# A change to a kernel

A Trainium2 kernel in raw Bass. Each change is traced through the code before it is run; then its result is given, and at the end why.

## The inputs

From the reference program:

~~~python
D_MODEL = 1024
BATCH = 1
SEQ = 1024
DEPTH = 1
MIX_WIDTH = D_MODEL
RWKV_WIDTH = MIX_WIDTH // 2
RWKV_HEAD_DIM = 64
RWKV_HEADS = RWKV_WIDTH // RWKV_HEAD_DIM
RWKV_DECAY_LORA = 64
RWKV_AAA_LORA = 64
RWKV_GATE_LORA = 128
RWKV_GN_EPS = 64e-5
GLA_WIDTH = MIX_WIDTH - RWKV_WIDTH
GLA_HEADS = 4
GLA_DV = GLA_WIDTH // GLA_HEADS
GLA_DK = GLA_DV // 2
GLA_KEY_WIDTH = GLA_HEADS * GLA_DK
GLA_GATE_LORA = 16
GLA_GATE_TEMP = 16.0
GLA_CHUNK = 64
CONV_WIDTH = 3
PLE_DIM = 256
D_FF = -(-8 * D_MODEL // (3 * 256)) * 256
NORM_EPS = 1e-6
RWKV_SPLITS = (RWKV_WIDTH, 2 * RWKV_WIDTH, 3 * RWKV_WIDTH,
               3 * RWKV_WIDTH + 2 * RWKV_DECAY_LORA,
               3 * RWKV_WIDTH + 2 * RWKV_DECAY_LORA + RWKV_AAA_LORA)
RWKV_IN_WIDTH = RWKV_SPLITS[-1] + RWKV_GATE_LORA
GLA_SPLITS = (2 * GLA_KEY_WIDTH + GLA_WIDTH, 2 * GLA_KEY_WIDTH + 2 * GLA_WIDTH)
GLA_IN_WIDTH = GLA_SPLITS[-1] + 2 * GLA_GATE_LORA
IN_WIDTH = RWKV_IN_WIDTH + GLA_IN_WIDTH
GRID_W = 64
def setup_inputs(seed=0):
    out = dict(first_inputs(seed))
    for name, value in second_inputs(seed + 1).items():
        if name != "x":
            out[name + "_2"] = value
    return out
def setup_inputs(seed=0):
    import zlib
    import numpy as np
    out = dict(_drawn_inputs(seed))
    spreads = {}
    factors = {'rwkv_ln_b': 5.857,
     'gla_a_up': 3.0,
     'ple_gate_b': 8.0,
     'ctx_2': 6.264,
     'c_ctx_2': 3.003,
     'b_ada_2': 3.407,
     'norm1_g_2': 8.0,
     'norm2_g_2': 22.074,
     'dw_bias_2': 36.919,
     'conv_ln_g_2': 51.803,
     'conv_ln_b_2': 47.371,
     'rpb_2': 25.1,
     'final_g_2': 21.769}
    for name, (base, spread) in spreads.items():
        noise = np.random.default_rng([zlib.crc32(name.encode()), seed]).standard_normal(out[name].shape)
        drawn = base * np.exp(spread * noise) if base else spread * noise
        out[name] = __import__('jax').numpy.asarray(drawn.astype(out[name].dtype))
    for name, factor in factors.items():
        out[name] = (out[name] * factor).astype(out[name].dtype)
    return out
~~~

## The kernel

This version passes the check below. Parts that the changes do not touch are left out, as marked.

~~~python
import math
from contextlib import ExitStack
import numpy as np
import concourse.bass as bass
from concourse import mybir
F32 = mybir.dt.float32
F32R = mybir.dt.float32r
ALU = mybir.AluOpType
ACTF = mybir.ActivationFunctionType
AX = mybir.AxisListType
PART = 128
TOK = 1024
# ... lines 13 to 21 left out
NSUB = 16
# ... lines 23 to 37 left out
def constants():
# ... lines 39 to 66 left out
    c["gram_mask"] = np.tile(m.reshape(CH, -1), (2, 1))
# ... lines 68 to 76 left out
    c["eye16"] = np.tile(np.eye(16, dtype=f).reshape(1, 1, 256), (32, 2, 1)).reshape(32, 512)
# ... lines 78 to 99 left out
    def one(self, *name):
        self.n += 1
        if name:
            self.at[name] = self.n
        return self.sem, self.step
# ... lines 105 to 113 left out
class Engine(Count):
    def __init__(self, nc, name, eng):
        super().__init__(nc, name, 1)
        self.queue, self.e, self.seen = eng, Mute(), {}
    def wait_ge(self, *marks):
        for counter, n in marks:
            if counter.real and n > self.seen.get(counter, 0):
                self.seen[counter] = n
                self.e.wait_ge(counter.sem, n * counter.step)
# ... lines 123 to 132 left out
def rep(ap, n):
    return ap.unsqueeze(1).to_broadcast([ap.shape[0], n] + list(ap.shape[1:]))
def rep_mid(ap, n):
    return ap.unsqueeze(2).to_broadcast([ap.shape[0], ap.shape[1], n, ap.shape[2]])
def rep_last(ap, n):
    return ap.to_broadcast([ap.shape[0], ap.shape[1], n])
H01 = [slice(0, 64), slice(64, 128)]
class Columns:
    def __init__(self):
        self.rows, self.at, self.n = [], {}, 0
    def add(self, name, ap2d):
        self.at[name] = self.n
        r = 0
        while r < ap2d.shape[0]:
            k = min(ap2d.shape[0] - r, PART - self.n % PART)
            self.rows.append((self.n, k, ap2d[r:r + k, :]))
            self.n += k
            r += k
class Kernel:
    def __init__(self, nc, ins, out):
        self.nc, self.i, self.out = nc, ins, out
        self.counters = []
        self.pe = self.engine("pe", nc.tensor)
        self.act = self.engine("act", nc.scalar)
        self.dve = self.engine("dve", nc.vector)
        self.pool = self.engine("pool", nc.gpsimd)
        self.sp = self.engine("sp", nc.sync)
        self.engines = (self.pe, self.act, self.dve, self.pool, self.sp)
        self.t_misc, self.t_h, self.t_st, self.t_in = (self.transfer(n) for n in ("t_misc", "t_h", "t_st", "t_in"))
        self.t_n, self.t_z, self.t_keep = (self.transfer(n) for n in ("t_n", "t_z", "t_keep"))
        self.t_k, self.t_r = ([self.transfer(f"{n}{k}") for k in range(8)] for n in ("t_k", "t_r"))
# ... lines 164 to 169 stand in the diff
        self.t_d = [self.transfer(f"t_d{n}") for n in range(2)]
        self.t_out = [self.transfer(f"t_out{n}") for n in range(2)]
        self.ps = nc.alloc_psum_tensor("ps", [PART, 8, HALF], F32)
        self.room, self.made, self.also = 0, 0, {}
        self.dram = {}
        for n, shape in (("h", (NBLK, PART, D)), ("rows", (4, D)), ("la", (NBLK, PART, 512)), ("sg", (2, NBLK + 1, PART, RW)), ("lo", (3, PART, TOK)),
                         ("nd", (2, LANES, PART, CH)), ("zd", (2, 8, 4, 2, 2, 16, 16)), ("v", (PART, 4, TOK)), ("y_gla", (PART, 4, TOK)),
                         ("rpb", (HEADS, RPB_R, GRID, PART))):
            self.dram[n] = nc.dram_tensor(f"{n}_dram", shape, F32, kind="Internal").ap()
    def engine(self, name, queue):
        e = Engine(self.nc, name, queue)
        self.counters.append(e)
        return e
    def transfer(self, name):
        t = Count(self.nc, name, 16)
        self.counters.append(t)
        return t
    def sb(self, name, shape, dt=F32):
        n = 4
        for s in shape[1:]:
            n *= s
        self.made += 1
        t = self.nc.alloc_sbuf_tensor_at(f"{name}_{self.made}", shape, dt, offset=self.base + self.room)
        self.room += -(-n // 32) * 32
        assert self.base + self.room <= self.nc.sbuf_usable_end, (name, self.room)
        return t
    def meet(self, me, name, *more):
# ... lines 197 to 221 left out
        i, sb = self.i, self.sb
# ... lines 223 to 250 left out
    def plan_block1(self):
        sb = self.sb
# ... lines 253 to 294 left out
        self.room = r6
        self.gsum_raw = sb("gsum_raw", [PART, 2 * GSLOT * CH])
        self.room = r2 + 4 * 4 * TOK
        self.g_E = [sb("g_E", [PART, 4, GSLOT, CH]) for k in range(2)]
        self.room = r3 + 75 * TOK + TOK // 2
        self.g_o = sb("g_o", [PART, 4, TOK])
        self.room = r3 + 17 * TOK * 4 + 256
        self.rp = sb("b_rp", [HEADS * RPB_R, PART])
        self.room = r3 + 64 * TOK - 4 * TOK
        self.g_tmp = sb("g_tmp", [PART, 2, TOK])
        self.room = r2
        self.rkv = sb("r_rkv", [PART, 12, TOK])
        r4 = self.room
        put = self.put
        self.rw = [[put(112 + 4 * k, "rwr", [PART, D]) for k in range(3)], [put(124 + 4 * k, "rwh", [PART, D], F32R) for k in range(2)],
                   [put(112 + 4 * k, "rwl", [PART, D], F32R) for k in range(3)]]
        self.r_zp = [put(132 + 4.03125 * k, "r_zp", [PART, TOK + 2]) for k in range(2)]
        self.r_sh = [put(140.0625, "r_sh", [PART, TOK]), put(196, "r_sh", [PART, TOK])]
        self.r_alo, self.r_aup = put(144.0625, "r_alo", [CH, TOK]), put(148.0625, "r_aup", [CH, RW])
        self.r_hsel, self.r_omka, self.eye = put(151, "r_hsel", [PART, 2]), put(151.0625, "r_omka", [PART, 4]), put(150.5, "eye", [PART, CH])
        self.bb, self.kk = put(152, "r_bb", [PART, 4, TOK]), put(168, "r_kk", [PART, 4, TOK])
        self.r_wlo, self.r_sglo, self.r_inv = put(152, "r_wlo", [PART, TOK]), put(160, "r_sglo", [PART, TOK]), put(164, "r_inv", [PART, TOK])
        self.r_w0, self.r_sg, self.r_wup = put(96, "r_w0", [PART, 2, RW]), [put(100 + 4 * k, "r_sg", [PART, 2, RW]) for k in range(2)], put(108, "r_wup", [PART, RW])
        self.r_kw = [put(100 + 4 * k, "r_wide", [PART, TOK]) for k in range(2)]
        self.r_t = [put(at, "r_t", [PART, TOK]) for at in (96, 108, 96, 196)]
        self.mod_rows = put(148.0625, "mod_rows", [DC, 4 * PART])
        self.VT = put(96, "s_VT", [PART, NSUB, 4, CH])
        self.room = self.r0 + 112 * 1024
# ... lines 323 to 329 stand in the diff
        self.room = self.r0 + 150 * 1024 + 800
        self.F, self.last = [sb("s_F", [PART, LANES, 1]) for k in range(3)], sb("s_last", [PART, LANES, 1])
        self.room = self.r0 + 32 * 1024
        self.AR, self.MM = ([sb(n, [PART, LANES, 2, CH]) for k in range(3)] for n in ("s_AR", "s_MM"))
        self.ZZ = [sb("s_ZZ", [PART, 4, 2, 2, CH]) for k in range(2)]
        self.room = self.r0 + 184 * 1024
        self.BKT, self.ZZ2, self.Z16 = [sb("s_BKT", [PART, LANES, 2, CH]) for k in range(3)], sb("s_ZZ2", [PART, LANES, 2, CH]), sb("s_Z16", [32, 2, 2, 16, 16])
        self.room = self.r0 + 16 * 1024
        self.NM, self.BK = [sb("s_NM", [PART, LANES, 2, CH]) for k in range(3)], sb("s_BK", [PART, LANES, 2, CH])
        self.r_sglo2, self.r_gup, self.r_hones = put(116, "r_sglo", [PART, TOK]), put(120, "r_gup", [PART, RW]), put(122, "r_hones", [PART, PART])
        self.r_hsel2, self.r_v = put(122.5, "r_hsel", [PART, 2]), put(168, "r_v", [PART, 4, TOK])
        self.r_sq, self.r_wide = [put(at, "r_sq", [PART, TOK]) for at in (124, 128)], [put(at, "r_wide", [PART, TOK]) for at in (112, 136)]
    def split_ring(self, name):
        return [[self.sb(name + part, [PART, D], F32 if part == "r" else F32R) for k in range(2)] for part in "rhl"]
    def put(self, kb, name, shape, dt=F32):
        self.room = self.r0 + int(1024 * kb)
        return self.sb(name, shape, dt)
    def plan_tail(self):
        put, wide, rows = self.put, [PART, DC, TOK], [PART, NBLK, D]
        hf, row = [PART, DC, HALF], [PART, D]
        self.o_w, self.o_wh, self.ys = put(32, "o_w", [PART, DC, D]), put(140, "o_wh", [PART, DC, D], F32R), put(172, "ys_h", wide, F32R)
        self.o_wl, self.ys_l = put(32, "o_wl", [PART, DC, D], F32R), put(0, "ys_l", wide, F32R)
        self.H = put(64, "H", rows)
        self.hn = [(put(96, "hn_h0", hf, F32R), put(112, "hn_l0", hf, F32R)), (put(32, "hn_h1", hf, F32R), put(48, "hn_l1", hf, F32R))]
        self.n_post, self.hs, self.n_pre = put(128, "n_post", row), put(132, "hs", row), put(136, "n_pre", row)
        self.hs4 = [put(188 + 4 * t, "hs4", row) for t in range(4)]
        self.fsum, self.act_g, self.act_h = put(0, "fsum", rows), put(128, "act_g", [PART, TOK]), put(132, "act_h", [PART, TOK])
        self.f1 = self.mlp_tiles(2, uw=156, uh=140, ul=156, dw=172, dl=172, dh=180, hh=188, hl=196)
# ... lines 358 to 473 left out
        sp, w = self.sp, blocks[j]
# ... lines 475 to 480 left out
        sp, w = self.sp, blocks[j]
# ... lines 482 to 503 left out
    def split_low(self, eng, tag, ring, blocks, j):
        n = blocks[j].shape[0] // PART * blocks[j].shape[1]
        eng.wait_ge(self.act[tag, "wh", j])
        if j >= 2:
            eng.wait_ge(self.pe[tag, j - 2])
        eng.e.tensor_tensor(ring[2][j % 2][:, 0:n], ring[0][j % 2][:, 0:n], ring[1][j % 2][:, 0:n].bitcast(F32), ALU.subtract) \
            .then_inc(*eng.one(tag, "wl", j))
# ... lines 511 to 571 left out
    def setup_sp(self):
        sp = self.sp
        sp.e.dma_start(self.ident[:], self.i["k_ident"]).then_inc(*self.t_misc.one("ident"))
        sp.wait_ge(self.dve["zeroed"])
        for at, k, src in self.columns.rows:
            sp.e.dma_start(self.rows[at % PART:at % PART + k, at // PART, 0:src.shape[1]], src).then_inc(*self.t_misc.one("rows"))
        self.meet(sp, "setup")
    def setup_pe(self):
        pe = self.pe
        pe.wait_ge(self.t_misc["rows"])
# ... lines 582 to 632 left out
    def gla_in_sp(self):
        sp, i, blocks = self.sp, self.i, self.gla_blocks()
# ... lines 635 to 641 left out
        for d in range(2):
            sp.e.dma_start(self.g_aup[16 * d:16 * d + 16, 256 * d:256 * d + 256], i["gla_a_up"][0, d]).then_inc(*self.t_misc.one())
            sp.e.dma_start(self.g_ab[:, 256 * d:256 * d + 256], i["gla_a_b"][0, d:d + 1, :].to_broadcast([PART, 256])) \
                .then_inc(*self.t_misc.one("g_ab"))
# ... lines 646 to 652 left out
        sp.e.dma_start(self.dram["rpb"].rearrange("h r q c -> (h r) q c"), rep(self.rp[:], GRID)).then_inc(*self.t_h.one("rpb"))
# ... lines 654 to 656 left out
        sp.e.dma_start(self.dram["la"].rearrange("n p c -> p n c"), self.g_la[:]).then_inc(*self.t_misc.one("la"))
        self.meet(sp, "gla_in", self.t_misc["la"], self.t_h["rpb"])
    def gla_in_pe(self):
        pe, blocks = self.pe, self.gla_blocks()
        def decays(t):
            pe.wait_ge(self.dve["alo"], self.t_misc["g_ab"], self.act["x_inv"])
# ... lines 663 to 666 left out
        after = {(j, 1): (lambda t=j - 2: decays(t)) for j in range(2, 6)}
        after[0, 1] = lambda: self.over_pe("x", NBLK, self.x_w[0][:].rearrange("p a b -> p (a b)"))
# ... lines 669 to 674 left out
    def gla_in_act(self):
# ... lines 676 to 685 left out
        act.e.activation(two(self.g_inv[:]), self.ps[:, 6:8, :], ACTF.Copy).then_inc(*act.one("x_inv"))
        act.wait_ge(act["cc"])
        hs = (slice(0, NBLK // 2), slice(NBLK // 2, NBLK))
        for j in range(13):
# ... lines 690 to 698 left out
            if j == 4:
                act.c.activation(self.g_qkv[:, 0:2, :], self.g_qkv[:, 0:2, :], ACTF.Copy, scale=CH ** -0.5).then_inc(*act.one())
# ... lines 701 to 711 left out
    def gla_in_dve(self):
# ... lines 713 to 726 left out
        for j in range(13):
# ... lines 728 to 734 left out
            to = self.g_alo[:] if j == 0 else z[:, 1:TOK + 1] if j < 9 else o[:]
            dve.c.tensor_tensor(two(to), self.bank2(j, rows), two(self.g_inv[0:rows]), ALU.mult).then_inc(*dve.one("g_read", j))
# ... lines 737 to 746 left out
            for t in (2 * j - 4, 2 * j - 3) if 2 <= j < 6 else ():
                dve.wait_ge(self.pe["g_la", t], self.t_misc["g_ab"])
# ... lines 749 to 761 left out
    def gla_scan_sp(self):
        sp, i, la = self.sp, self.i, self.dram["la"]
        sp.e.dma_start(self.g_eye[:], i["k_stack_eye"]).then_inc(*self.t_misc.one())
        sp.e.dma_start(self.gsum_raw[:], i["k_gsum"]).then_inc(*self.t_misc.one())
        sp.e.dma_start(self.gmask[:].rearrange("p a c -> p (a c)"), i["k_gla_mask"]).then_inc(*self.t_misc.one("gmask"))
# ... lines 767 to 797 left out
    def gla_scan_pe(self):
# ... lines 799 to 807 left out
        pe.wait_ge(act["gsum"], act["g_VT", 3], dve["g_VT", 7], self.t_misc["gmask"])
# ... lines 809 to 862 left out
    def gla_scan_act(self):
        pe, act, dve, ps = self.pe, self.act, self.dve, self.ps
        L = [slice(0, 2), slice(2, 4)]
        self.gla_high_act(0)
        act.wait_ge(self.t_misc["gmask"])
        self.part_act(self.gsum[:].rearrange("p a c -> p (a c)"), self.gsum_raw[:], "gsum")
        for b in range(4):
            act.wait_ge(pe["g_VT", b])
            act.e.activation(self.g_VT[:, 2 * b:2 * b + 2].rearrange("p c l v -> p (c l v)"), ps[:, b, :], ACTF.Copy).then_inc(*act.one("g_VT", b))
# ... lines 872 to 879 left out
        def keys(n, d):
            act.wait_ge(pe["g_sc", n, d])
            act.e.activation(self.g_KeT[n % 2][:, L[d]], ps[:, 2 + 2 * d:4 + 2 * d, 448:512], ACTF.Copy).then_inc(*act.one("g_KeT", n, d))
        for u in range(-2, NSUB):
            n, g = u + 1, u + 2
            if 0 <= u < NSUB - 1:
                act.wait_ge(dve["g_S", u - 1])
                for l in range(4):
                    last = (CH - 1, 0)[l // 2]
                    act.e.activation(self.g_S[(u + 1) % 2][:, l, :], self.g_S[u % 2][:, l, :], ACTF.Copy,
# ... lines 890 to 896 left out
            if 0 <= u < NBLK:
                act.wait_ge(pe["g_oo", u])
                for d in range(2):
                    act.e.activation(self.gla_out_of(u, d), self.gla_made(d), ACTF.Copy).then_inc(*act.one("g_o", u))
# ... lines 901 to 909 left out
    def gla_scan_dve(self):
        pe, act, dve, ps = self.pe, self.act, self.dve, self.ps
        L = [slice(0, 2), slice(2, 4)]
# ... lines 913 to 916 left out
        dve.wait_ge(act["gsum"], self.t_misc["gmask"])
        def scores(n, d):
            SM, P = self.g_SM[d], self.g_P[n % 2][:, L[d]]
            last = (CH - 1, 0)[d]
            dve.wait_ge(act["g_KeT", n, d])
            dve.c.tensor_tensor(SM[:], ps[:, 2 + 2 * d:4 + 2 * d, 0:GLEV * CH + 1], rep(self.gmask[:, d], 2), ALU.mult).then_inc(*dve.one("g_sm", n, d))
# ... lines 923 to 927 left out
        for u in range(-2, NSUB):
# ... lines 929 to 933 left out
            for d in range(2) if g < NSUB else ():
                W, E = self.gla_tokens(g, d), self.g_E[g % 2][:, L[d]]
                dve.wait_ge(act["g_E", g, 1, d])
                dve.e.tensor_tensor(self.g_Kb[g % 2][:, L[d]], rep_mid(self.g_qkv[:, 2:4, W], GLEV + 1), E[:, :, 0:GLEV + 1], ALU.mult).then_inc(*dve.one())
                if u >= 0:
                    dve.wait_ge(pe["g_oo", u])
                dve.e.tensor_tensor(self.g_Qs[g % 2][:, L[d]], rep_mid(self.g_qkv[:, 0:2, W], GLEV + 1), E[:, :, 1:GSLOT], ALU.mult).then_inc(*dve.one("g_Qs", g, d))
            if 0 <= u < NSUB - 1:
                S = self.g_S[(u + 1) % 2][:].rearrange("p (d l) v -> p d (l v)", d=2)
# ... lines 943 to 996 left out
    def rwkv_in_sp(self):
        sp, i, blocks, sg = self.sp, self.i, self.rwkv_blocks(), self.dram["sg"]
# ... lines 999 to 1002 left out
        for dst, src in ((self.r_hsel[:], i["k_head_sel"]), (self.r_aup[:], i["rwkv_a_up"][0]), (self.eye[:], i["k_stack_eye"])):
            sp.e.dma_start(dst, src).then_inc(*self.t_misc.one())
        for d in range(2):
            sp.e.dma_start(self.r_wup[CH * d:CH * d + CH, :], i["rwkv_w_up"][0, d]).then_inc(*self.t_misc.one())
            sp.e.dma_start(self.r_w0[:, d, :], i["rwkv_w0"][0, d:d + 1, :].to_broadcast([PART, RW])).then_inc(*self.t_misc.one("r_small"))
# ... lines 1008 to 1026 left out
        for t, n in ((self.tri[:].rearrange("p a b -> p (a b)"), i["k_tri"]), (self.gram_mask[:].rearrange("p a b c -> p (a b c)"), i["k_gram_mask"]),
                     (self.lev_mask[:].rearrange("p a b c -> p (a b c)"), i["k_lev_mask"][:, 4 * 2 * CH:])):
            sp.e.dma_start(t, n).then_inc(*self.t_misc.one())
# ... lines 1030 to 1032 left out
        sp.e.dma_start(self.eye16[:].rearrange("p d b c -> p (d b c)"), i["k_eye16"]).then_inc(*self.t_misc.one("r_const"))
# ... lines 1034 to 1037 left out
    def rwkv_job_pe(self, kind, n):
        pe, act, dve, ps = self.pe, self.act, self.dve, self.ps
        if kind == "sg":
            pe.wait_ge(self.t_misc["r_small"], act["r_wlo"], dve["sg", n - 1] if n else act["xr_inv"])
# ... lines 1042 to 1066 left out
    def rwkv_in_pe(self):
        blocks, after = self.rwkv_blocks(), {}
# ... lines 1069 to 1080 left out
        self.pe.wait_ge(self.t_misc["r_const"], self.act["av", 3])
# ... lines 1082 to 1088 left out
    def rwkv_job_act(self, kind, n):
# ... lines 1090 to 1105 left out
        elif kind == "VT":
# ... lines 1107 to 1109 left out
            act.e.activation(self.VT[:, :, n, :], self.ps[:, 6:8, :].rearrange("p b (t c) -> p (b t) c", c=CH), ACTF.Copy).then_inc(*act.one("VT", n))
    def rwkv_in_act(self):
        act, dve, blocks = self.act, self.dve, self.rwkv_blocks()
        act.wait_ge(self.pe["xr", "over"])
        act.e.activation(two(self.r_inv[:]), self.ps[:, 6:8, :], ACTF.Copy).then_inc(*act.one("xr_inv"))
# ... lines 1115 to 1191 left out
            dve.c.scalar_tensor_tensor(out=s[0:rows], in0=s[0:rows], scalar=0.5, in1=z[0:rows, 1:TOK + 1], op0=ALU.mult, op1=ALU.subtract) \
                .then_inc(*dve.one())
            if j >= 11:
                dve.wait_ge(self.pe["VT", j - 11], self.t_k[j - 11]["v", j - 11])
            dve.c.scalar_tensor_tensor(out=dst, in0=s[0:rows], scalar=mu, in1=z[0:rows, 1:TOK + 1], op0=ALU.mult, op1=ALU.add) \
                .then_inc(*dve.one("r_sh", j))
            if j in (4, 6, 7, 9, 11, 12, 14):
                self.ada_bias_dve(4 + (4, 6, 7, 9, 11, 12, 14).index(j))
            if (j + 1, 0) in self.RJOBS:
                self.rwkv_job_dve(*self.RJOBS[j + 1, 0])
            if j == 10:
                self.scaled_keys_dve(2)
            if 11 <= j < 14:
                self.scaled_kk_dve(j - 11)
        self.scaled_keys_dve(3)
        self.scaled_kk_dve(3)
        self.ada_bias_dve(11)
        self.ada_gain_dve()
        dve.wait_ge(self.pe["mod_rows"])
        dve.e.tensor_copy(self.mod_rows[:], self.ps[0:DC, 5, :]).then_inc(*dve.one("mod_rows"))
        self.meet(dve, "rwkv_in")
    def rwkv_zero_pool(self):
        pool = self.pool
        pool.wait_ge(self.pe["r", 14])
        for x in (self.ZZ[0][:], self.ZZ[1][:], self.B[:, 0:4, :]):
            pool.e.memset(x, 0.0).then_inc(*pool.one())
    def blocks_there(self, eng, counter, n, ks):
# ... lines 1219 to 1225 stand in the diff
        if n >= 2:
            eng.wait_ge(self.pe["l4", n - 2, 1], self.dve["zz", n - 2, 1])
        for k in ks:
            eng.e.dma_start(self.ZZ[n % 2][16 * k:16 * k + 16, :, :, :, 16 * (k % 4):16 * (k % 4) + 16].rearrange("i x d w c -> i (x d w) c"),
                            zd[n % 2, k].rearrange("x d w i c -> i (x d w) c")).then_inc(*counter.one("in", n))
    def rwkv_scan_sp(self):
        sp, sg, pe, dve = self.sp, self.dram["sg"], self.pe, self.dve
        nd, zd = self.dram["nd"], self.dram["zd"]
# ... lines 1234 to 1255 stand in the diff
                         (self.r_sglo2[:], self.dram["lo"][2])):
            sp.e.dma_start(dst, src).then_inc(*self.t_misc.one("ro"))
        sp.e.dma_start(self.r_v[:], self.dram["v"]).then_inc(*self.t_keep.one("v_back"))
        self.meet(sp, "rwkv_scan", self.t_misc["ro"], self.t_keep["v_back"])
    def hb(self, d, b, at=0):
        return self.ps[:, 4 * d + b, at:at + 256].rearrange("p (l t) -> p l t", t=CH)
    def fb(self, d, b):
        return self.ps[:, 4 * d + b, :].rearrange("p (l t) -> p l t", t=PART)
    def heads_pe(self, d, b, wide, at, terms, *name):
        pe = self.pe
        for x in range(4):
            for H in H01:
                for n, (lhsT, rhs) in enumerate(terms):
                    r, at_x = rhs(4 * d + x, H), x * wide + at
                    mm = pe.e.matmul(self.ps[H, 4 * d + b, at_x:at_x + r.shape[-1]], lhsT(4 * d + x, H), r, start=(n == 0), stop=(n == len(terms) - 1))
        mm.then_inc(*pe.one(*name))
    def cum_pe(self, t):
        pe = self.pe
        pe.wait_ge(self.t_in["sig", t])
        for d in range(2):
            for x in range(4):
                mm = pe.e.matmul(self.ps[:, 4 * d + 3, blk(x)], self.sig[:, d, blk(x)], self.tri[:, d, :], start=True, stop=True)
            mm.then_inc(*pe.one("cum", t, d))
    def right_sides_pe(self, u):
        pe, act, dve = self.pe, self.act, self.dve
        tok = [w[0] // CH for w in self.gla_where(u // 2, u % 2)]
        S, AR, MM = self.S[u % 2], self.AR[u % 3], self.MM[u % 3]
        for d in range(2):
            pe.wait_ge(dve["scaled", u, d], self.pool["zero"])
            if u:
                pe.wait_ge(act["U", u - 1, d], self.yes(u - 1)["y", u - 1, d])
            self.heads_pe(d, 2, CH, 0, ((lambda l, H: MM[H, l, 0, :], lambda l, H: self.VT[H, tok[l // 4], l % 4, :]),
# ... lines 1288 to 1290 left out
    def rwkv_scan_pe(self):
        pe, act, dve, ps = self.pe, self.act, self.dve, self.ps
        for u in range(-2, NSUB):
            n, m = u + 2, u + 1
            sums = u % 2 == 0 and (u + 4) // 2 < NBLK
            if u >= 0:
                tok = [w[0] // CH for w in self.gla_where(u // 2, u % 2)]
                S, XT, AR, BKT, MM, NM = self.S[u % 2], self.XT[u % 2], self.AR[u % 3], self.BKT[u % 3], self.MM[u % 3], self.NM[u % 3]
                v = lambda l, H: self.VT[H, tok[l // 4], l % 4, :]
            if n < NSUB:
                AR_n = self.AR[n % 3]
                for w, name in ((0, "gb"), (1, "gk")):
# ... lines 1303 to 1313 left out
            if u == NSUB - 1:
                pe.wait_ge(self.t_misc["ro"])
# ... lines 1316 to 1327 left out
            if u >= 0:
                for d in range(2):
                    self.heads_pe(d, 2, CH, 0, ((lambda l, H: S[H, l, :], lambda l, H: AR[H, l, 1, :]), (v, lambda l, H: MM[H, l, 1, :]),
                                                (lambda l, H: self.U[H, l, :], lambda l, H: NM[H, l, 1, :])), "yy", u, d)
            if n < NSUB:
                for d in range(2):
                    pe.wait_ge(dve["nm", n, d])
# ... lines 1335 to 1345 left out
            if 0 <= m < NSUB:
                NM_m, ZZ, ZZ2 = self.NM[m % 3], self.ZZ[m % 2], self.ZZ2
                pe.wait_ge(self.t_z["in", m], self.t_zb["in", m])
# ... lines 1349 to 1371 left out
    def exps_act(self, t):
        act, pe, dve, ps = self.act, self.pe, self.dve, self.ps
        L = [slice(0, 4), slice(4, 8)]
        for d in range(2):
            cum = ps[:, 4 * d + 3, :].rearrange("p (l s t) -> p l s t", l=4, s=2)
            inc, edge, end = (slice(1, CH + 1), slice(0, CH))[d], (slice(0, 1), slice(CH, CH + 1))[d], (slice(CH - 1, CH), slice(0, 1))[d]
            act.wait_ge(pe["cum", t, d])
            if t:
                act.wait_ge(dve["pr", 2 * t - 1])
            act.e.activation(self.Eb[:, L[d], :, inc], cum, ACTF.Exp).then_inc(*act.one())
            act.e.activation(self.Eb[:, L[d], :, edge], cum[:, :, :, end], ACTF.Exp, scale=-1.0).then_inc(*act.one())
            act.e.activation(self.En[:, L[d]], cum, ACTF.Exp, scale=-1.0).then_inc(*act.one("Ei", t, d))
    def rwkv_scan_act(self):
        pe, act, dve, ps = self.pe, self.act, self.dve, self.ps
        L = [slice(0, 4), slice(4, 8)]
        for u in range(-2, NSUB):
            if u >= 0:
                for d in range(2):
                    act.wait_ge(pe["rh", u, d])
                    act.e.activation(self.Rn[:, L[d]], self.hb(d, 2), ACTF.Copy, scale=-1.0).then_inc(*act.one("Rn", u, d))
                for d in range(2):
                    act.wait_ge(pe["uu", u, d])
                    act.e.activation(self.U[:, L[d]], self.hb(d, 2, 256), ACTF.Copy).then_inc(*act.one("U", u, d))
            if 0 <= u < NSUB // 2:
                for d in range(2):
                    tok = self.gla_where(u // 2, u % 2)[d][0]
                    act.wait_ge(pe["yy", u, d])
                    act.e.activation(self.B[:, 0:4, tok:tok + CH], self.hb(d, 2), ACTF.Copy).then_inc(*act.one("y", u, d))
            if u + 2 < NSUB:
                for d in range(2):
# ... lines 1402 to 1407 stand in the diff
    def rwkv_scan_pool(self):
# ... lines 1409 to 1429 stand in the diff
            p, q, k = 15 - s, s, 15 - s
            zn, nn = 512, 256
            part = self.tmp16[:, 0:2 * k * (s + 1)].rearrange("p (d i c) -> p d i c", d=2, i=k)
            rows = both(Z, zn + (q + 1) * 16, p, [[16, k], [1, s + 1]])
            pivot = both(Z, zn + q * 16, p * 16 + p, [[0, k], [1, s + 1]])
            col = both(N, nn + (q + 1) * 16 + q, p, [[16, k], [0, s + 1]])
            dve.c.tensor_tensor(part, col, pivot, ALU.mult).then_inc(*dve.one())
            dve.c.tensor_tensor(rows, rows, part, ALU.subtract).then_inc(*dve.one())
        if end == 15:
            dve.c.tensor_copy(self.Z16[:, :, 0], self.Z16[:, :, 1].rearrange("p d i c -> p d c i")).then_inc(*dve.one("x16", n))
    def rwkv_scan_dve(self):
        pe, act, dve, ps = self.pe, self.act, self.dve, self.ps
        L = [slice(0, 4), slice(4, 8)]
        rkv = self.rkv
        dve.e.memset(self.last[:], 1.0).then_inc(*dve.one())
        dve.wait_ge(self.t_misc["r_const"])
        for d in range(2):
            dve.at["scaled", 0, d] = dve.n
        def both(x, y):
            return bass.AP(tensor=x.tensor, offset=x.offset, ap=[x.ap[0], [y.offset - x.offset, 2]] + list(x.ap[1:]))
        def products(n):
            t, AR, BK, F = n // 2, self.AR[n % 3], self.BK, self.F[n % 3]
            (tok, s), (tok_b, s_b) = self.gla_where(t, n % 2)
            W, W_b = slice(tok, tok + CH), slice(tok_b, tok_b + CH)
            def decays(at, at_b):
                return both(self.Eb[:, L[0], s, at:at + CH], self.Eb[:, L[1], s_b, at_b:at_b + CH])
            def lanes(x):
                return x.rearrange("p (d x) t -> p d x t", d=2)
            Ei, Ex, En = decays(1, 0), decays(0, 1), both(self.En[:, L[0], s], self.En[:, L[1], s_b])
            end = both(self.Eb[:, L[0], s, CH:CH + 1], self.Eb[:, L[1], s_b, 0:1])
            dve.wait_ge(act["Ei", t, 0], act["Ei", t, 1])
            if n >= 3:
                dve.wait_ge(pe["yy", n - 3, 1])
            if n:
                dve.wait_ge(pe["tr", n - 1, 1])
            dve.c.tensor_tensor(lanes(F[:]), lanes(self.last[:]), end, ALU.mult).then_inc(*dve.one())
            dve.e.tensor_tensor(lanes(AR[:, :, 0]), both(self.kk[:, :, W], self.kk[:, :, W_b]), Ex, ALU.mult).then_inc(*dve.one())
            dve.e.tensor_tensor(lanes(BK[:, :, 0]), both(self.bb[:, :, W], self.bb[:, :, W_b]), En, ALU.mult).then_inc(*dve.one())
# ... lines 1468 to 1474 stand in the diff
                S, Sn = self.S[u % 2], self.S[(u + 1) % 2]
                for d in range(2):
# ... lines 1477 to 1487 stand in the diff
                    dve.e.tensor_tensor(Sn[:, L[d]], Sn[:, L[d]], rep_last(self.F[m % 3][:, L[d]], CH), ALU.mult).then_inc(*dve.one("scaled", m, d))
            if u >= NSUB // 2:
                for d in range(2):
                    tok = self.gla_where(u // 2, u % 2)[d][0]
                    yv = self.B[:, 0:4, tok:tok + CH]
                    dve.wait_ge(pe["yy", u, d], act["y", NSUB - 1 - u, 1 - d])
                    dve.e.tensor_tensor(yv, yv, self.hb(d, 2), ALU.add).then_inc(*dve.one("y", u, d))
            if u == NSUB - 2:
                for c in range(4):
                    self.rwkv_rk_dve(c)
            if u + 3 < NSUB:
                products(u + 3)
            if 0 <= m < NSUB:
                for d in range(2):
                    dve.wait_ge(pe["p4", m, d])
                    dve.e.tensor_tensor(self.T[:, L[d]], self.hb(d, 0), rep(self.lev_mask[:, 0, d], 4), ALU.mult).then_inc(*dve.one("t4", m, d))
            if 0 <= m < NSUB:
                for d in range(2):
                    dve.wait_ge(pe["l4", m, d])
                    dve.e.tensor_tensor(self.ZZ2[:, L[d]], self.ZZ[m % 2][:, :, d],
                                        self.fb(d, 1).rearrange("p l (w c) -> p l w c", w=2), ALU.subtract).then_inc(*dve.one("zz", m, d))
# ... lines 1509 to 1522 stand in the diff
        sp.e.dma_start(self.B[:, 4:8, :], self.dram["y_gla"]).then_inc(*self.t_in.one("y_gla_back"))
        self.chunks_sp("o", self.o_w, "w_out")
        sp.wait_ge(self.pe["ro_sums", 3])
        self.row_sp(self.n_post, self.i["norm_mix_post"], self.t_b[0], "n_post")
        sp.wait_ge(self.pe["ro_bonus", 3])
        for t in range(NBLK):
            sp.e.dma_start(self.H[:, t, :], self.i["x"].rearrange("b (n p) c -> n p (b c)", p=PART)[t]).then_inc(*self.t_r[t].one("x", t))
        self.meet(sp, "rwkv_out", self.t_in["y_gla_back"])
    def chunks_sp(self, tag, dst, name, *free):
        self.sp.wait_ge(*free)
        for k in range(DC):
            self.sp.e.dma_start(dst[:, k, :], self.i[name][0][blk(k), :]).then_inc(*self.t_k[k].one(tag, k))
    def chunk_high_act(self, tag, high, x, k):
        self.act.wait_ge(self.t_k[k][tag, k])
        self.part_act(high[:, k, :], x[:, k, :], tag, "wh", k)
    def low_in_place(self, eng, low, x, high, *name):
        eng.e.tensor_tensor(low, x, high.bitcast(F32), ALU.subtract).then_inc(*eng.one(*name))
    def head_sum_pe(self, src, base, *name):
        pe = self.pe
        for h in range(2):
            mm = pe.e.matmul(self.ps[:, base + h, :], self.r_hones[:], src[:, half(h)], start=True, stop=True)
        mm.then_inc(*pe.one(*name))
    def rwkv_bonus_pe(self, c, base):
        self.pe.wait_ge(self.dve["ro_rk", c])
        self.head_sum_pe(self.rkv[:, c, :], base, "ro_bonus", c)
    def rwkv_out_pe(self):
        pe, dve, act = self.pe, self.dve, self.act
# ... lines 1550 to 1596 left out
    def rwkv_out_act(self):
# ... lines 1598 to 1606 left out
        def wide(c):
# ... lines 1608 to 1610 left out
            act.e.activation(self.r_wide[c % 2][:].rearrange("p (b h w) -> p b h w", b=NBLK, h=2),
                             self.st[:, 1, 16 * c:16 * c + 16].rearrange("p (b h) -> p b h", h=2).unsqueeze(3).to_broadcast([PART, NBLK, 2, CH]),
                             ACTF.Copy).then_inc(*act.one("ro_wide", c))
# ... lines 1614 to 1715 left out
        act.e.activation(junk, x, ACTF.Square, accum_out=self.st[:, 0, c]).then_inc(*act.one(tag, "sq", t))
# ... lines 1717 to 1754 left out
        sp, i = self.sp, self.i
# ... lines 1756 to 1822 left out
        sp, pe = self.sp, self.pe
# ... lines 1824 to 1843 left out
    def part_act(self, high, x, *name):
        self.act.e.activation(high, x, ACTF.Copy).then_inc(*self.act.one(*name))
    def part_dve(self, low, x, high, *name):
        self.dve.e.tensor_tensor(low, x, high.bitcast(F32), ALU.subtract).then_inc(*self.dve.one(*name))
    def mlp_pe(self, tag, f, nblk, nb, x, read, turn, ready, between=lambda: None):
        pe, act, dve, ps = self.pe, self.act, self.dve, self.ps
        def ups(g, order):
# ... lines 1851 to 1853 left out
            for b, h in order:
                pair = b if nb == 2 else s
                back = g - 1 if nb == 2 else g - 2
                if h == 0:
                    pe.wait_ge(read(back, b) if back >= 0 else dve[{"f": "n1", "m": "n7"}[tag], "h", NBLK - 2 + pair])
# ... lines 1859 to 2003 left out
    def ple_sp(self):
        sp, i, pe = self.sp, self.i, self.pe
        sp.wait_ge(pe["f", "up", self.LAST, 1])
        sp.e.dma_start(self.p_row[:], i["p"].rearrange("a b (n p) c -> p (a b n) c", p=PART)).then_inc(*self.t_in.one("p"))
        sp.e.dma_start(self.pj[:], i["ple_proj"][0].rearrange("(c p) n -> p c n", p=PART)).then_inc(*self.t_misc.one("pj"))
# ... lines 2009 to 2070 left out
    def ple_act(self):
        act, pe, dve = self.act, self.pe, self.dve
        act.wait_ge(self.t_misc["pj"], dve["f", "hl", self.LAST])
# ... lines 2074 to 2084 left out
        for t in range(NBLK):
            act.wait_ge(pe["pp", t])
            act.e.activation(two(self.e[:, t, :]), self.bank2(t), ACTF.Copy).then_inc(*act.one("e", t))
        self.h2_high_act(0)
        self.h2_high_act(1)
        for t in range(NBLK + 1):
            if t == NBLK - 1:
                act.wait_ge(dve["gb", t])
                self.split_high_act("u", self.cw, self.in2_blocks(), 0)
            if t < NBLK:
                act.wait_ge(dve["gb", t])
# ... lines 2096 to 2120 left out
    def ple_dve(self):
# ... lines 2122 to 2141 left out
        for t in range(NBLK + 1):
# ... lines 2143 to 2147 left out
            if t < NBLK:
                dve.wait_ge(pe["gate", t])
                dve.c.tensor_tensor(self.bank2(t), self.bank2(t), two(self.b_row[:]), ALU.add).then_inc(*dve.one("gb", t))
# ... lines 2151 to 2169 left out
    def ada_act(self, q):
        act, g, k = self.act, q // DC, q % DC
        act.wait_ge(self.t_a[q % 4]["aw", q])
        for who in self.ada_whos(q):
# ... lines 2174 to 2177 left out
            to = self.a_t[who] if k else (self.a_x, self.a_c)[who][g % 2]
            act.e.activation(to[:], self.aw[q % 4][:], ACTF.Copy, scale=self.cc[:, k, who:who + 1]).then_inc(*act.one("ada", q, who))
# ... lines 2180 to 2215 left out
    def mixers2_sp(self):
        sp, i, pe, act, dve = self.sp, self.i, self.pe, self.act, self.dve
        blocks = self.in2_blocks()
        sp.e.dma_start(self.crow[:], i["ctx_2"].rearrange("a (n p) c -> p (a n) c", p=PART)).then_inc(*self.t_in.one("ctx"))
        sp.e.dma_start(self.swap[:], i["k_swap"]).then_inc(*self.t_misc.one("swap"))
        for j in range(2, 20):
            self.split_load_sp("u", self.cw, blocks, j, self.pool if j == 2 else self.dve)
            if j == 15:
                sp.wait_ge(pe["VV", 3])
                sp.e.dma_start(self.rope[0][:], i["k_rope_cos"]).then_inc(*self.t_misc.one())
                sp.e.dma_start(self.rope[1][:], i["k_rope_sin"]).then_inc(*self.t_misc.one("rope"))
        sp.wait_ge(dve["ln_sum"])
        sp.e.dma_start(self.cmask[:], i["k_col_mask"]).then_inc(*self.t_misc.one())
        sp.e.dma_start(self.aeye[:], i["k_stack_eye"]).then_inc(*self.t_misc.one("a_const"))
# ... lines 2230 to 2266 left out
    def swap_pe(self, c, src, base, *ready):
        pe = self.pe
        pe.wait_ge(self.t_misc["swap"], *ready)
# ... lines 2270 to 2295 left out
        after = {(j, 0): (lambda j=j: self.context_product_pe(j)) for j in range(8, 16)}
        after[0, 0] = lambda: self.hx_turn_pe(NBLK - 2)
        after[1, 0] = lambda: self.hx_turn_pe(NBLK - 1)
        after[1, 1] = self.context_pe
        for n in range(4):
            after[9 + n, 1] = lambda n=n: self.values_turn_pe(n)
        after[13, 1] = lambda: self.swap_pe(4, self.kr[:, 0, :], 6, act["u", 12], act["VV", 3])
        after[15, 1] = lambda: self.swap_pe(5, self.kr[:, 1, :], 6, act["u", 13], dve["rope", 4])
# ... lines 2304 to 2317 left out
    def mixers2_act(self):
# ... lines 2319 to 2326 left out
        for j in range(20):
# ... lines 2328 to 2338 left out
            elif j < 12:
# ... lines 2340 to 2342 left out
                act.e.activation(two(self.vT[n % 2][:]), self.bank2(j), ACTF.Copy).then_inc(*act.one("u", j))
                if n:
                    act.wait_ge(pe["VV", n - 1])
                act.e.activation(self.vcT[:], self.ps[:, 4, 0:CTX], ACTF.Copy).then_inc(*act.one("kvc", j))
                act.at["vT", n] = act.n
                self.values_out_act(n - 1)
            else:
                dst = self.q[:, j - 16, :] if j >= 16 else self.kr[:, j - 12, :]
                act.e.activation(two(dst), self.bank2(j), ACTF.Copy, scale=self.SC if j >= 16 else 1.0).then_inc(*act.one("u", j))
                if j < 16:
                    act.e.activation(self.kc[:, j - 12, :], self.ps[:, 4, 0:CTX], ACTF.Copy).then_inc(*act.one("kvc", j))
# ... lines 2354 to 2376 left out
    def values_out_act(self, n):
# ... lines 2378 to 2381 left out
        act.e.activation(self.VVe[:, :, blk(n)], self.turned(6), ACTF.Copy).then_inc(*act.one())
        act.e.activation(self.vc[:, :, blk(n)], self.ps[:, 5, 0:CTX].rearrange("p (a c) -> p a c", a=2), ACTF.Copy).then_inc(*act.one("VV", n))
    def mixers2_dve(self):
# ... lines 2385 to 2411 left out
        def rope(c, base):
            src, dst = (self.q[:, c, :], self.qr[:, c, :]) if c < 4 else (self.kr[:, c - 4, :], self.kr[:, c - 4, :])
            dve.wait_ge(pe["rope", c], self.t_misc["rope"])
# ... lines 2415 to 2482 left out
        sp = self.sp
        self.meet(sp, "attention")
    def attention_pe(self):
# ... lines 2486 to 2527 left out
        pe.wait_ge(self.t_misc["a_const"])
# ... lines 2529 to 2544 left out
    def attention_act(self):
# ... lines 2546 to 2557 left out
        def turned(g, n):
# ... lines 2559 to 2561 left out
            act.e.activation(self.PT[:, 2 * n * HALF:(2 * n + 1) * HALF], ps[:, 4 + 2 * n, :], ACTF.Copy).then_inc(*act.one("PT", g, n))
        def folded(t):
            act.wait_ge(pe["fold", t])
            for n in range(2):
                tok = (2 * t + n) * GRID
                act.e.activation(self.Ya[:, :, tok:tok + GRID], ps[:, 7, :].rearrange("p (u n c) -> p n u c", u=4, n=2)[:, n], ACTF.Copy).then_inc(*act.one("Y", t))
# ... lines 2568 to 2579 left out
    def attention_dve(self):
        pe, act, dve, ps = self.pe, self.act, self.dve, self.ps
        dve.wait_ge(self.t_misc["a_const"])
        def softmax(g):
            t, pr = divmod(g, 4)
            nctx, high, s_win, s_ctx = self.a_st[t % 2]
            if t == 0:
                dve.e.tensor_tensor(self.bias[:, pr], self.bias[:, pr], rep(self.cmask[:], RPB_R), ALU.add).then_inc(*dve.one("bias"))
# ... lines 2588 to 2623 left out
        sp, i = self.sp, self.i
# ... lines 2625 to 2658 left out
    def y2_high_act(self, t):
        act = self.act
        act.e.activation(self.y2_h[:, 0:4, blk(t)], self.Ya[:, :, blk(t)], ACTF.Copy).then_inc(*act.one())
        act.e.activation(self.y2_h[:, 4:8, blk(t)], self.Yc[:, :, blk(t)], ACTF.Copy).then_inc(*act.one("y2_h", t))
# ... lines 2663 to 2772 left out
        sp, out = self.sp, self.out.rearrange("b (n p) c -> n p (b c)", p=PART)
# ... lines 2774 to 2795 left out
~~~

## The check

Each version is built for the chip and then run in the instruction-level simulator with its race detector on. The run must end, and the outputs must be finite and agree with the reference within bounds. A version can fail by a data race, a semaphore race, a deadlock, NaN or inf, wrong values, a read of memory that it has not written, or a refusal by the build. The simulator fills memory that was never written with NaN and refuses most reads of bytes that still belong to an earlier tile.

## Change 1, to the kernel above

~~~diff
--- before.py
+++ after.py
@@ -164,6 +164,7 @@
         self.t_b = [self.transfer(f"t_b{k}") for k in range(4)]
         self.t_lat = [self.transfer(f"t_lat{k}") for k in range(2)]
         self.t_zb, self.t_nb = self.transfer("t_zb"), self.transfer("t_nb")
+        self.t_no = self.transfer("t_no")
         self.t_x = [self.transfer(f"t_x{k}") for k in range(3)]
         self.t_a = [self.transfer(f"t_a{k}") for k in range(4)]
         self.t_w = [self.transfer(f"t_w{n}") for n in range(2)]
@@ -323,7 +324,7 @@
         self.tri, self.gram_mask, self.lev_mask = sb("tri", [PART, 2, PART]), sb("gram_mask", [PART, 2, 2, CH]), sb("lev_mask", [PART, 2, 2, CH])
         self.sig = sb("sig", [PART, 2, RW])
         self.En, self.Eb = sb("s_En", [PART, LANES, 2, CH]), sb("s_Eb", [PART, LANES, 2, CH + 1])
-        self.eye16, self.N16 = sb("eye16", [32, 2, 16, 16]), sb("s_N16", [32, 2, 16, 16])
+        self.eye16, self.N16 = sb("eye16", [32, 2, 16, 16]), [sb("s_N16", [32, 2, 16, 16]) for k in range(2)]
         self.XT, self.S = ([sb(n, [PART, LANES, CH]) for k in range(2)] for n in ("s_XT", "s_S"))
         self.T, self.Rn, self.U = (sb(n, [PART, LANES, CH]) for n in ("s_T", "s_Rn", "s_U"))
         self.tmp16 = put(150, "s_tmp16", [32, 128])
@@ -1219,7 +1220,7 @@
         nd = self.dram["nd"]
         for k in ks:
             for d in range(2):
-                eng.e.dma_start(self.N16[4 * k:4 * k + 4, d], nd[n % 2, 4 * d:4 * d + 4, 16 * k:16 * k + 16, 16 * (k % 4):16 * (k % 4) + 16]) \
+                eng.e.dma_start(self.N16[n % 2][4 * k:4 * k + 4, d], nd[n % 2, 4 * d:4 * d + 4, 16 * k:16 * k + 16, 16 * (k % 4):16 * (k % 4) + 16]) \
                     .then_inc(*counter.one("in", n))
     def inverse_back(self, eng, counter, n, ks):
         zd = self.dram["zd"]
@@ -1234,22 +1235,23 @@
         def sig(t):
             sp.wait_ge(pe["cum", t - 1, 1])
             sp.e.dma_start(self.sig[:], sg[:, t].rearrange("d p c -> p d c")).then_inc(*self.t_in.one("sig", t))
+        def back(n):
+            sp.wait_ge(dve["x16", n])
+            sp.e.dma_start(zd[n % 2].rearrange("k x d w i c -> (k x) (d w i c)"), self.Z16[:].rearrange("p d w i c -> p (d w i c)")) \
+                .then_inc(*self.t_z.one("out", n))
+            sp.wait_ge(self.t_z["out", n], self.pool["zero"])
+            self.inverse_back(sp, self.t_z, n, range(0, 8, 2))
         sig(1)
         for n in range(NSUB):
             sp.wait_ge(dve["nm", n, 1])
-            sp.e.dma_start(nd[n % 2].rearrange("l p c -> p l c"), self.NM[n % 3][:, :, 0, :]).then_inc(*self.t_n.one("out", n))
+            sp.e.dma_start(nd[n % 2].rearrange("l p c -> p l c"), self.NM[n % 3][:, :, 0, :]).then_inc(*self.t_no.one("out", n))
+            sp.wait_ge(self.t_no["out", n])
+            self.blocks_there(sp, self.t_n, n, range(0, 5))
             if n:
-                sp.wait_ge(self.t_z["out", n - 1], self.pool["zero"])
-                self.inverse_back(sp, self.t_z, n - 1, range(0, 8, 2))
-            sp.wait_ge(self.t_n["out", n])
-            self.blocks_there(sp, self.t_n, n, range(0, 5))
+                back(n - 1)
             if n % 2 and (n + 3) // 2 < NBLK:
                 sig((n + 3) // 2)
-            sp.wait_ge(dve["x16", n])
-            sp.e.dma_start(zd[n % 2].rearrange("k x d w i c -> (k x) (d w i c)"), self.Z16[:].rearrange("p d w i c -> p (d w i c)")) \
-                .then_inc(*self.t_z.one("out", n))
-        sp.wait_ge(self.t_z["out", NSUB - 1])
-        self.inverse_back(sp, self.t_z, NSUB - 1, range(0, 8, 2))
+        back(NSUB - 1)
         i = self.i
         sp.wait_ge(dve["pr", NSUB - 1])
         for dst, src in ((self.r_hones[:], i["k_head_ones"]), (self.r_hsel2[:], i["k_head_sel"]), (self.r_gup[:], i["rwkv_g_up"][0]),
@@ -1402,6 +1404,8 @@
                     act.wait_ge(pe["tr", u + 2, d])
                     act.e.activation(self.BKT[(u + 2) % 3][:, L[d]].rearrange("p l w c -> p l (w c)"), self.fb(d, 0), ACTF.Copy) \
                         .then_inc(*act.one("BKT", u + 2, d))
+                act.wait_ge(self.t_z["out", u + 1] if u + 1 >= 0 else self.t_misc["r_const"])
+                act.e.activation(self.Z16[:, :, 1], self.eye16[:], ACTF.Copy).then_inc(*act.one("one", u + 2))
             if u % 2 == 0 and (u + 4) // 2 < NBLK:
                 self.exps_act((u + 4) // 2)
         self.meet(act, "rwkv_scan")
@@ -1409,21 +1413,19 @@
         pool = self.pool
         pool.e.memset(self.S[0][:], 0.0).then_inc(*pool.one("zero"))
         for n in range(NSUB + 1):
+            if n < NSUB:
+                pool.wait_ge(self.t_no["out", n])
+                self.blocks_there(pool, self.t_nb, n, range(5, 8))
             if n:
                 pool.wait_ge(self.t_z["out", n - 1], pool["zero"])
                 self.inverse_back(pool, self.t_zb, n - 1, range(1, 8, 2))
-            if n < NSUB:
-                pool.wait_ge(self.t_misc["r_const"])
-                pool.e.tensor_copy(self.Z16[:, :, 1], self.eye16[:]).then_inc(*pool.one("one", n))
-                pool.wait_ge(self.t_n["out", n])
-                self.blocks_there(pool, self.t_nb, n, range(5, 8))
         self.meet(self.pool, "rwkv_scan")
     def substitute_dve(self, n, first, end):
         dve = self.dve
         if first == 0:
-            dve.wait_ge(self.pool["one", n])
+            dve.wait_ge(self.act["one", n])
             dve.wait_ge(self.t_n["in", n], self.t_nb["in", n])
-        N, Z = self.N16[:, 0], self.Z16[:, 0, 1]
+        N, Z = self.N16[n % 2][:, 0], self.Z16[:, 0, 1]
         def both(x, second, first, rest):
             return bass.AP(tensor=x.tensor, offset=x.offset + first, ap=[x.ap[0], [second - first, 2]] + rest)
         for s in range(first, end):
@@ -1468,7 +1470,14 @@
             dve.e.tensor_tensor(lanes(AR[:, :, 1]), both(rkv[:, 0:4, W], rkv[:, 0:4, W_b]), Ei, ALU.mult).then_inc(*dve.one())
             dve.e.tensor_tensor(lanes(BK[:, :, 1]), both(rkv[:, 4:8, W], rkv[:, 4:8, W_b]), En, ALU.mult).then_inc(*dve.one())
             dve.c.tensor_copy(lanes(self.last[:]), end).then_inc(*dve.one("pr", n))
+        def masked(w, n):
+            to, name = ((self.NM[n % 3], "nm"), (self.MM[n % 3], "mm"))[w]
+            for d in range(2):
+                dve.wait_ge(pe[("gb", "gk")[w], n, d])
+                dve.e.tensor_tensor(to[:, L[d]].rearrange("p l a b -> p l (a b)"), self.fb(d, w),
+                                    rep(self.gram_mask[:, d].rearrange("p a b -> p (a b)"), 4), ALU.mult).then_inc(*dve.one(name, n, d))
         products(0)
+        masked(0, 0)
         for u in range(-2, NSUB):
             n, m = u + 2, u + 1
             if 0 <= u < NSUB - 1:
@@ -1477,11 +1486,7 @@
                     dve.wait_ge(pe["ss", u, d])
                     dve.e.tensor_tensor(Sn[:, L[d]], S[:, L[d]], self.hb(d, 3), ALU.add).then_inc(*dve.one("S", u, d))
             if n < NSUB:
-                for w, to, name in ((0, self.NM[n % 3], "nm"), (1, self.MM[n % 3], "mm")):
-                    for d in range(2):
-                        dve.wait_ge(pe[("gb", "gk")[w], n, d])
-                        dve.e.tensor_tensor(to[:, L[d]].rearrange("p l a b -> p l (a b)"), self.fb(d, w),
-                                            rep(self.gram_mask[:, d].rearrange("p a b -> p (a b)"), 4), ALU.mult).then_inc(*dve.one(name, n, d))
+                masked(1, n)
             if u >= 0 and m < NSUB:
                 dve.wait_ge(dve["S", u, 1])
                 for d in range(2):
@@ -1509,14 +1514,15 @@
                 for d in range(2):
                     dve.wait_ge(pe["p5", m, d])
                     dve.e.tensor_tensor(self.T[:, L[d]], self.hb(d, 0), rep(self.lev_mask[:, 1, d], 4), ALU.mult).then_inc(*dve.one("t5", m, d))
-            if n < NSUB:
-                self.substitute_dve(n, 0, 4)
             if 0 <= m < NSUB:
                 for d in range(2):
                     dve.wait_ge(pe["l5", m, d])
                     dve.e.tensor_tensor(self.XT[m % 2][:, L[d]], self.ZZ2[:, L[d], 1], self.hb(d, 1), ALU.subtract).then_inc(*dve.one("xt", m, d))
+            if n + 1 < NSUB:
+                dve.wait_ge(self.t_n["in", n], self.t_nb["in", n])
+                masked(0, n + 1)
             if n < NSUB:
-                self.substitute_dve(n, 4, 15)
+                self.substitute_dve(n, 0, 15)
         self.meet(dve, "rwkv_scan")
     def rwkv_out_sp(self):
         sp = self.sp
~~~

### Trace

1. The diff, in order.
- A new DMA counter `t_no`.
- `N16` becomes two tiles; XT, S, T, Rn and U shift after it.
- `blocks_there` writes `N16[n % 2]`.
- SP: NM's store counts on `t_no`, the blocks are fetched before `back(n - 1)`, and `back` joins Z16's store with the return to ZZ.
- ACT takes over the copy of `eye16` into `Z16[:, :, 1]`.
- Pool loses that copy and fetches blocks first.
- `substitute_dve` waits on `act["one", n]` and reads `N16[n % 2]`.
- DVE: `masked(w, n)`; the "nm" product for n + 1 moves to the end of the previous trip, and the substitution runs whole after it.

2. Space. From r0 + 112 KiB = 114688: masks 3072, sig 4096, En 4096, Eb 4160, eye16 2048, N16 now 4096, XT 4096, S 4096, T/Rn/U 6144. The sum is 35904, so the end is 150592. `mod_rows` starts at 151616 and `tmp16` at 153600. En, Eb, eye16 and N16[0] do not move, and the late loads (`r_sglo2` to `r_hsel2`, 118784 to about 125448) stay within sig and En. The shifted tiles are first written in the scan. Space closes.

3. Operands of the ACT copy. `Z16[:, :, 1]` and `eye16[:]` are both [32, 2, 16, 16] fp32 in SBUF from the same start partition, and Copy from SBUF to SBUF is legal for ScalarE. eye16's load precedes "r_const", and ACT waits for that at u = -2. The write at u = -2 is "one", 0, which is what `substitute_dve(0, ...)` awaits. This closes.

4. Can ACT overwrite Z16 under a reader? At u = -1 it writes identity 1 after `t_z["out", 0]`; at u = 5, identity 7 after out 6; at u = 13, identity 15 after out 14. Each store follows `dve["x16", n]`, the final DVE operation on Z16 for that n. DVE's next writes, to slot 0 included, wait for `act["one", n]`, so the DMA has read everything. This closes on a chain of three waits.

5. Is N16 reused too early? DMA for n writes `N16[n % 2]`, last read by substitution n - 2. nm n is issued in DVE trip u = n - 3 after that trip's xt; substitution n - 2 was in trip n - 4. SP waits for `dve["nm", n, 1]`, and Pool waits for `t_no["out", n]`, which follows it. For n = 2: nm 2 comes in trip -1, substitution 0 in trip -2. This closes.

6. Is NM reused too early? `masked(0, n + 1)` in trip u writes NM[(u + 3) % 3] = NM[u % 3], which PE still reads in "yy" of u. In the same trip `products(u + 3)` runs first and waits for `pe["yy", n - 3, 1]` with n = u + 3, which is yy u of the second direction. The Trainium skill's TensorE page states that MATMULs complete in program order, so direction 0 is covered. The store of NM slot 0 for u ended long before. This closes.

7. Counters. nm n + 1 waits for `t_n["in", n], t_nb["in", n]`, so block fetches of n + 1 cannot add to either counter while fetches of n are in flight. The same wait keeps nd[n % 2] from being overwritten while read. On `t_no`, out n + 1 needs nm n + 1, hence Pool's fetches of n, hence Pool's own wait on out n. On `t_z`, out n + 1 follows x16 n + 1, in DVE trip n - 1, after t4 of m = n; that needs p4 n, after PE's wait on `t_z["in", n], self.t_zb["in", n]`. So no out increment can stand in for a missing in increment, the hazard the skill's DMA page warns about for two transfers sharing a semaphore. ACT's wait on out n is met only after all earlier in transfers have ended. This closes; zd[n % 2] is protected alike.

8. Does the new order cycle? First trips: DVE does products 0, then nm 0 on gb 0. Trip -2: mm 0, products 1 (waiting for tr 0, which needs nm 0), then fetches of 0, then gb 1. PE reaches gb 1 in trip -1, after tr 0. Then substitution 0 needs one 0, which ACT gives after BKT 0. SP at n = 1 sees nm 1, fetches, then performs back(0) after x16 0. ACT in trip -1 waits for out 0 after BKT 1, and tr 1 needs only nm 1. No cycle.

9. Middle, u = 4: DVE does S 4, mm 6, products 7, t4 to xt of m = 5, then nm 7 and substitution 6. PE issues gb 7 at the head of trip 5; products 7 and xt 5 are already issued. ACT's "one", 6 precedes `exps_act(4)`, which waits for pr 7 of this trip. SP reaches fetch 6 before back(5), and nm 6 came in trip 3. Last: u = 13 has n = 15, so nm 16 is skipped and substitution 15 feeds `back(15)`; Pool's n = 16 returns its odd blocks. No cycle here either.

10. Lost implied orders. nm n once followed S u and stood next to mm n; now it precedes both. For bank 0, the transposes still wait for nm. Bank 1 is read by mm n before t4 m, upon which the l4 writes depend by data through T. For bank 3, `cum_pe` itself waits only for sig, and its bank is read by DVE's S u. Its call and any wait on `dve["S", u, ...]` are in omitted PE lines; the printed lines show no conflict.

11. sig moved behind `back`. For t = 4, n = 5: back(4) needs x16 4 of DVE trip 2, while PE needs sig 4 in trip 4. sig still waits for cum 3, so it does not overwrite live data.

12. Weighing. Space, fetch, store, substitution and counters all close on printed waits. The riskiest new access is the early write of NM[u % 3] by `masked(0, n + 1)`, closed by `dve.wait_ge(pe["yy", n - 3, 1])` in `products`. The remaining doubt is bank 3's order against cum, undecided by printed code. The forecast is a pass.

Verdict before the run: it passes the check (chance of passing: 71 in 100).

### Result

The version passed the check.

## Why change 1 passed

A near version failed with a semaphore race:

~~~text
SemaphoreRace: SP (I-577) increments semaphore 109:t_n from 176 to 192 and is not ordered after DVE (I-25010)'s wait for it >= 176, which can be met by SP (I-566) (incremented it to 32), SP (I-567) (incremented it to 48), SP (I-568) (incremented it to 64), SP (I-569) (incremented it to 80), SP (I-570) (incremented it to 96), SP (I-571) (incremented it to 112), SP (I-572) (incremented it to 128), SP (I-573) (incremented it to 144), SP (I-574) (incremented it to 160), SP (I-575) (incremented it to 176) and also by SP (I-567) (incremented it to 48), SP (I-568) (incremented it to 64), SP (I-569) (incremented it to 80), SP (I-570) (incremented it to 96), SP (I-571) (incremented it to 112), SP (I- [cut]
~~~

From that version to this one:

~~~diff
--- before.py
+++ after.py
@@ -165,4 +165,5 @@
         self.t_lat = [self.transfer(f"t_lat{k}") for k in range(2)]
         self.t_zb, self.t_nb = self.transfer("t_zb"), self.transfer("t_nb")
+        self.t_no = self.transfer("t_no")
         self.t_x = [self.transfer(f"t_x{k}") for k in range(3)]
         self.t_a = [self.transfer(f"t_a{k}") for k in range(4)]
@@ -1244,6 +1245,6 @@
         for n in range(NSUB):
             sp.wait_ge(dve["nm", n, 1])
-            sp.e.dma_start(nd[n % 2].rearrange("l p c -> p l c"), self.NM[n % 3][:, :, 0, :]).then_inc(*self.t_n.one("out", n))
-            sp.wait_ge(self.t_n["out", n])
+            sp.e.dma_start(nd[n % 2].rearrange("l p c -> p l c"), self.NM[n % 3][:, :, 0, :]).then_inc(*self.t_no.one("out", n))
+            sp.wait_ge(self.t_no["out", n])
             self.blocks_there(sp, self.t_n, n, range(0, 5))
             if n:
@@ -1414,5 +1415,5 @@
         for n in range(NSUB + 1):
             if n < NSUB:
-                pool.wait_ge(self.t_n["out", n])
+                pool.wait_ge(self.t_no["out", n])
                 self.blocks_there(pool, self.t_nb, n, range(5, 8))
             if n:
@@ -1519,4 +1520,5 @@
                     dve.e.tensor_tensor(self.XT[m % 2][:, L[d]], self.ZZ2[:, L[d], 1], self.hb(d, 1), ALU.subtract).then_inc(*dve.one("xt", m, d))
             if n + 1 < NSUB:
+                dve.wait_ge(self.t_n["in", n], self.t_nb["in", n])
                 masked(0, n + 1)
             if n < NSUB:
~~~

The weakest point was `t_n`, on which DVE waits for the fetch of N16. Moving `masked(0, n + 1)` ahead of the substitution lets nm n + 1 release SP's next store early.

In the near version that store counted on `t_n` too. One store and ten fetches (five k, two d) give 11 × 16 = 176, the value DVE I-25010 waits for. The message lists SP I-566 to I-575 as the fetches up to 176, and I-577 as the step to 192, likely store 1. Its `dve["nm", n, 1]` did not follow DVE's wait, and SP did not wait for the fetches before that store, so its early engine increments could fill in for an unfinished fetch. The rule is the message's, and the skill's DMA page gives the same hazard for two transfers on one semaphore.

Here `dve.wait_ge(self.t_n["in", n], self.t_nb["in", n])` stands before `masked(0, n + 1)`, so every increment for n + 1 follows nm n + 1 and hence that wait. `t_no` moves the store off `t_n`; alone it would leave fetches of n + 1 ordered neither after the wait nor after the increments it counts (not run). In the old kernel SP's wait on `dve["x16", n]` came before the next store.

On a chip. No chip run of this version is shown, and a pass in the simulator leaves that open.

The trace in hindsight. The forecast was right. Step 7 decided it: it quotes the moved-up wait on `t_n` and `t_nb` and shows that fetches of n + 1 cannot count while those of n are in flight. Step 11 is false in saying that sig moved: in the old loop the wait on `dve["x16", n - 1]`, Z16's store and the return of n - 1 already came before sig in trip n, so its place after them is unchanged and its conclusion stands. Step 12 ranked the NM write above the counter as the riskiest access, though the near run broke at the counter. Step 10 left bank 3 open because its PE lines are left out; the pass settles that for the simulator only. Steps 7 to 9 and 11 also took the order on PE partly from left-out lines. Recounted: 35904 bytes, end 150592, nm n in trip n - 3 and substitution n - 2 in trip n - 4 all hold.

To carry over. When a producer step is moved ahead of the consumer's wait in a DMA loop, check that the next transfer on the same counter still starts only after that wait or after the increments that the wait counts; a separate counter for one of the two transfers does not by itself order successive trips.
